# A change to a kernel

A Trainium2 kernel in raw Bass. Each change is traced through the code before it is run; then its result is given, and at the end why.

## The inputs

From the reference program:

~~~python
D_MODEL = 1024
BATCH = 1
SEQ = 512
DEPTH = 2
N_MIXERS = 2
N_CONV = (DEPTH + 1) // 2
N_ATTN = DEPTH // 2
CONV_WIDTH = 31
N_HEADS = 16
HEAD_DIM = D_MODEL // N_HEADS
BLOCK_Q = 128
PEER_HEADS = 8
PEER_DQ = 256
PEER_DQH = PEER_DQ // 2
N_KEYS = 128
N_EXPERTS = N_KEYS * N_KEYS
PEER_TOPK = 16
PEER_CHUNK = 128
ADA_CHUNKS = 6
EPS = 1e-6
kernel_name = 'hybrid_conv_stickbreak_peer_adaln'
_drawn_inputs = setup_inputs
def setup_inputs(seed: int = 0) -> dict:
    key = jax.random.key(seed)
    ks = jax.random.split(key, 24)
    D = D_MODEL
    n = jax.random.normal
    f = jnp.float32
    inv = D ** -0.5
    return {
        'x': n(ks[0], (BATCH, SEQ, D), f),
        'c': n(ks[1], (BATCH, D), f),
        'ada_w': n(ks[2], (DEPTH, D, ADA_CHUNKS * D), f) * (0.5 * inv),
        'ada_b': n(ks[3], (DEPTH, ADA_CHUNKS * D), f) * 0.01,
        'norm_mix_g': 1.0 + 0.02 * n(ks[4], (DEPTH, D), f),
        'norm_ffn_g': 1.0 + 0.02 * n(ks[5], (DEPTH, D), f),
        'cv_w_in': n(ks[6], (N_CONV, D, 2 * D), f) * inv,
        'cv_b_in': n(ks[7], (N_CONV, 2 * D), f) * 0.01,
        'cv_w_dw': n(ks[8], (N_CONV, CONV_WIDTH, D), f) * CONV_WIDTH ** -0.5,
        'cv_b_dw': n(ks[9], (N_CONV, D), f) * 0.01,
        'cv_ln_g': 1.0 + 0.02 * n(ks[10], (N_CONV, D), f),
        'cv_ln_b': n(ks[11], (N_CONV, D), f) * 0.01,
        'cv_w_out': n(ks[12], (N_CONV, D, D), f) * inv,
        'cv_b_out': n(ks[13], (N_CONV, D), f) * 0.01,
        'sb_w_qkv': n(ks[14], (N_ATTN, D, 3 * N_HEADS * HEAD_DIM), f) * inv,
        'sb_w_o': n(ks[15], (N_ATTN, N_HEADS * HEAD_DIM, D), f) * (N_HEADS * HEAD_DIM) ** -0.5,
        'pk_w_q': n(ks[16], (DEPTH, D, PEER_HEADS * PEER_DQ), f) * inv,
        'pk_keys': n(ks[17], (DEPTH, PEER_HEADS, 2, N_KEYS, PEER_DQH), f) * PEER_DQH ** -0.5,
        'pk_u': n(ks[18], (DEPTH, N_EXPERTS, D), f) * inv,
        'pk_v': n(ks[19], (DEPTH, N_EXPERTS, D), f),
        'final_g': 1.0 + 0.02 * n(ks[20], (D,), f),
    }
def setup_inputs(seed=0):
    import zlib
    import numpy as np
    out = dict(_drawn_inputs(seed))
    spreads = {}
    factors = {'norm_mix_g': 2.736,
     'cv_b_in': 4.221,
     'cv_b_dw': 3.205,
     'cv_ln_g': 2.922,
     'cv_ln_b': 4.126,
     'cv_b_out': 3.014,
     'final_g': 2.939}
    for name, (base, spread) in spreads.items():
        noise = np.random.default_rng([zlib.crc32(name.encode()), seed]).standard_normal(out[name].shape)
        drawn = base * np.exp(spread * noise) if base else spread * noise
        out[name] = __import__('jax').numpy.asarray(drawn.astype(out[name].dtype))
    for name, factor in factors.items():
        out[name] = (out[name] * factor).astype(out[name].dtype)
    return out
~~~

## The kernel

This version passes the check below. Parts that the changes do not touch are left out, as marked.

~~~python
from contextlib import ExitStack, contextmanager
import concourse.bass as bass
from concourse import mybir
F32 = mybir.dt.float32
I32 = mybir.dt.int32
U32 = mybir.dt.uint32
ALU = mybir.AluOpType
ACT = mybir.ActivationFunctionType
AX = mybir.AxisListType
P = 128
D = 1024
SEQ = 512
DEPTH = 2
KB = D // P
TILES = SEQ // P
HALF = 2 * P
WIDTH = 31
HEADS = 16
HD = D // HEADS
PAIRS = HEADS // 2
PH = 8
NK = 128
TOPK = 16
PICKS = PH * TOPK
EPS = 1e-6
LOWEST = -3.0e38
NC = 256
CHUNK = KB * NC
UR = 8
VR = 4
BATCH = 8
BATCHES = PICKS // BATCH
ROUNDS = 4
ROUND = NK // ROUNDS
GROUPS = ROUND
GROUP = HALF // GROUPS
PER_BATCH = NK // (2 * BATCHES)
EARLY = 4
COLS = {}
_at = 0
for _name, _n in (("c", KB), ("g_mix", DEPTH * KB), ("g_ffn", DEPTH * KB), ("b_in", 2 * KB), ("w_dw", KB * WIDTH),
                  ("b_dw", KB), ("ln_g", KB), ("ln_b", KB)):
    COLS[_name] = (_at, _n)
    _at += _n
N_COLS = _at
CHAIN = [("ada", 0, 0, 12), ("ada", 0, 1, 6),
# ... lines 47 to 52 left out
BASE = {}
# ... lines 54 to 57 left out
ADA_CHUNKS = 6 * D // NC
ADA_PART = ADA_CHUNKS // 2
ASIDE = 6
SH1, SC1, G1, SH2, SC2, G2 = range(0, ADA_CHUNKS, D // NC)
class Steps:
    def __init__(self, engine, sem, met):
        self.engine, self.sem, self.met, self.count, self.static = engine, sem, met, 0, 0
    def apart(self):
        self.engine.sem_inc(self.met, 1)
    def __call__(self, instruction):
        instruction.then_inc(self.sem, 1)
        self.count = self.count + 1
        self.static += 1
        self.engine.wait_ge(self.sem, self.count)
    def behind(self, instruction):
        instruction.then_inc(self.sem, 1)
        self.engine.wait_ge(self.sem, self.count)
        self.count = self.count + 1
        self.static += 1
    def free(self, instruction):
        instruction.then_inc(self.sem, 1)
        self.count = self.count + 1
        self.static += 1
    def settle(self):
        self.engine.wait_ge(self.sem, self.count)
    @contextmanager
    def loop(self, times, per):
        base, static = self.count, self.static
        with self.engine.Fori(0, times) as i:
            self.count = i * per + base
            yield i
            assert self.static - static == per, (self.static - static, per)
        self.count, self.static = base + times * per, static + times * per
assert GROUPS == ROUND and GROUP * ROUND <= 512 and BATCHES % 2 == 0
def build(nc, a, out):
    with ExitStack() as ctx:
        def sb(name, shape, dt=F32):
            return ctx.enter_context(nc.sbuf_tensor(name, shape, dt))
        def ps(name):
            return ctx.enter_context(nc.psum_tensor(name, [P, 512], F32))
        def sem(name):
            return ctx.enter_context(nc.semaphore(name))
        x = sb("x", [P, TILES, D])
        mod_rows = sb("mod_rows", [P, 3 * D])
        g1_row, sh2_row, sc2_row = (mod_rows[:, i * D:(i + 1) * D] for i in range(3))
        g2_row = sb("g2_row", [P, D])
        u_rows = sb("u_rows", [P, UR, D])
        v_rows = sb("v_rows", [P, VR, D])
        weights = sb("weights", [P, 2, CHUNK])
        h_rows = sb("h_rows", [P, 2, D])
        h_t = sb("h_t", [P, KB, HALF])
        scratch = sb("scratch", [P, 2 * D + 10 * NK])
        region = sb("region", [P, 2 * ROUND * HALF])
        cols = sb("cols", [P, N_COLS])
        mod_cols = sb("mod_cols", [P, 4, KB])
        c_act = sb("c_act", [P, KB])
        c_pad = sb("c_pad", [P, KB, 2 * ADA_CHUNKS - 1])
        ada_rows = sb("ada_rows", [ADA_CHUNKS, NC])
        ada_bias = sb("ada_bias", [ADA_CHUNKS, NC])
# ... lines 117 to 126 left out
        iota_keys = sb("iota_keys", [P, NK])
# ... lines 128 to 136 left out
        best = sb("best", [P, 2, TOPK])
        best_i = sb("best_i", [P, 2, TOPK], U32)
        place_i = sb("place_i", [P, 2, 2, TOPK], U32)
        place_f = sb("place_f", [P, 2, 2, TOPK])
        best_of = sb("best_of", [P, 2, 2, TOPK])
        pre_idx = sb("pre_idx", [P, 2, TOPK])
        best_all = sb("best_all", [P, 2, PH, TOPK])
        gate_sum = sb("gate_sum", [P, PH])
        gate_inv = sb("gate_inv", [P, PH])
        xn = scratch[:, 0:D]
        qs = scratch[:, D:2 * D].rearrange("p (s n) -> p s n", s=2)
        rankings = [scratch[:, 2 * D:], mod_rows[:, D:D + 10 * NK]]
        list_ = [r[:, 0:2 * NK].rearrange("p (c n) -> p c n", c=2) for r in rankings]
# ... lines 150 to 153 left out
        y_tmp = scratch[:, 2 * D + 512:3 * D]
        hot2 = scratch[:, 0:2 * GROUP * NK].rearrange("p (s t n) -> p s t n", s=2, t=GROUP)
        hot1 = scratch[:, 2 * GROUP * NK:2 * GROUP * (NK + ROUND)].rearrange("p (s t n) -> p s t n", s=2, t=GROUP)
        y = mod_rows[:, 0:D]
        pick_t = mod_rows[:, D:D + 3 * HALF].rearrange("p (m t) -> p m t", m=3)
        e_act = mod_rows[:, 2 * D:2 * D + 2 * HALF].rearrange("p (s t) -> p s t", s=2)
        aside = ([u_rows[:, i:i + 2, :].rearrange("p r n -> p (r n)") for i in range(0, UR, 2)] +
                 [v_rows[:, i:i + 2, :].rearrange("p r n -> p (r n)") for i in range(0, VR, 2)])[:ASIDE]
        sub_keys = u_rows[:, 0:2 * PH * NK // D, :].rearrange("p r n -> p (r n)")
        keys_t = region[:, 0:4096].rearrange("p (k t) -> p k t", k=KB)
        values = region[:, 4096:8192].rearrange("p (t n) -> p t n", t=TILES)
        q_t = region[:, 8192:10240].rearrange("p (k t) -> p k t", k=KB)
        beta = region[:, 10240:12288].rearrange("p (e t n) -> p e t n", e=2, t=2)
# ... lines 167 to 169 left out
        PAST = WIDTH - 1
        u_t = region[:, 0:KB * (PAST + HALF)].rearrange("p (k t) -> p k t", k=KB)
        c_t = region[:, 2288:4336].rearrange("p (k t) -> p k t", k=KB)
        c_sq = region[:, 4336:6384].rearrange("p (k t) -> p k t", k=KB)
        gate_sig = region[:, 6384:6896].rearrange("p (s t) -> p s t", s=2)
        ln_rstd = region[:, 6896:7152]
        b_out_row = region[:, 7168:8192]
        g_ffn_row = region[:, 15360:16384]
        final_row = region[:, 0:1024]
        gates_t = region[:, :].rearrange("p (g i t) -> p g i t", g=2, t=HALF)
        out_e = [ps(f"out_e{i}") for i in range(4)]
        acc = [ps("acc0"), ps("acc1")]
        mid = [ps("mid0"), ps("mid1")]
        zed = [out_e[0:2], out_e[2:4]]
        def col(name, i=None, n=1):
            at, size = COLS[name]
            return cols[:, at:at + size] if i is None else cols[:, bass.ds(i + at, n)]
# ... lines 187 to 207 left out
        u_used, v_used = sem("u_used"), sem("v_used")
# ... lines 209 to 211 left out
        picks_t_full, picks_t_ready, hots_ready, gates_full, gates_ready = map(
            sem, ("picks_t_full", "picks_t_ready", "hots_ready", "gates_full", "gates_ready"))
        e_dots_full, e_gelu_ready, e_act_ready, vtab_used, e_out_full = map(
            sem, ("e_dots_full", "e_gelu_ready", "e_act_ready", "vtab_used", "e_out_full"))
        act_steps, dve_steps, pool_steps = sem("act_steps"), sem("dve_steps"), sem("pool_steps")
        pool_waits_met, dve_waits_met = sem("pool_waits_met"), sem("dve_waits_met")
        out_ready, stored = sem("out_ready"), sem("stored")
        CREDIT = 2
        U_CREDIT, V_CREDIT = BATCH, BATCH
        def acc_done(stage, l, h):
            return CREDIT + BASE[stage, l, h] + {s[:3]: s[3] for s in CHAIN}[stage, l, h]
        def half_no(l, h):
            return 2 * l + h
        def norm_no(l, h, which, tt):
            return (half_no(l, h) * 2 + which) * 2 + tt
        N_NORMS = 4 * 2 * DEPTH
        PK = {(l, h): half_no(l, h) * 8 for l in range(DEPTH) for h in range(2)}
        halves = [slice(0, KB // 2), slice(KB // 2, KB)]
        block = ctx.enter_context(nc.Block())
        def dense_no(l, g, i=0):
            return (l * ROUNDS + g) * ROUND + i
        ORDER = [("ada", 0, 0), ("ada", 0, 1), ("mix", 0, 0), ("sel", 0, 0), ("ada", 1, 0), ("mix", 0, 1),
# ... lines 234 to 236 left out
        def _(sp):
# ... lines 238 to 242 left out
            def tables(l, before):
                def block_in(i, s, first):
                    n = i + dense_no(l, 0)
                    sp.wait_ge(*((acc_full, before - 1 + s) if first else (e_dots_full, n - 1)))
                    sp.dma_start(weights[:, s, 0:D], a["u_t"][bass.ds(i + l * NK, 1), :, :].rearrange("a p n -> p (a n)")
                                 ).then_inc(utab_in[s], 16)
                    if not first:
                        sp.wait_ge(vtab_used, n - 1)
                    sp.dma_start(weights[:, s, D:2 * D], a["pk_v"][bass.ds((i + l * NK) * NK, NK), :]).then_inc(vtab_in[s], 16)
                for s in range(2):
                    block_in(s, s, True)
# ... lines 254 to 260 left out
                def load(i, s, free, value):
                    if free is not None:
                        sp.wait_ge(free, value)
                    sp.dma_start(weights[:, s, :], source[bass.ds(i, 1), :, :].rearrange("a p n -> p (a n)")
                                 ).then_inc(weights_in[s], 16)
# ... lines 266 to 327 left out
            def stage_indices(q, b, par, dst):
                steps(nc.gpsimd.tensor_copy(idx_now[:, dst, par, :], pick_idx[:, q % 2, bass.ds(b * BATCH, BATCH)]))
            def u_row(q, b, par, r):
                pool.wait_ge(u_used, (b + q * BATCHES) * BATCH + (r + 1 + U_CREDIT - UR))
                steps.apart()
                nc.gpsimd.indirect_dma_start(u_rows[:, r, :], None, a["pk_u"], bass.IndirectOffsetOnAxis(
                    ap=idx_now[:, 0, par, r:r + 1], axis=0)).then_inc(u_in[r], 16)
            def v_row(q, b, par, r):
                pool.wait_ge(v_used, (b + q * BATCHES) * BATCH + (r + 1 + V_CREDIT - VR))
                steps.apart()
                nc.gpsimd.indirect_dma_start(v_rows[:, r % VR, :], None, a["pk_v"], bass.IndirectOffsetOnAxis(
                    ap=idx_now[:, 1, par, r:r + 1], axis=0)).then_inc(v_in[r % VR], 16)
            def indices(q, b, par, dst):
                pool.wait_ge(*((u_used, (b + q * BATCHES) * BATCH + (1 + U_CREDIT - BATCH)) if dst == 0 else
                               (v_used, (b + q * BATCHES) * BATCH + (1 + V_CREDIT - BATCH))))
                steps.apart()
                stage_indices(q, b, par, dst)
            def both(q, b, par, after):
                indices(q, b, par, 1)
                if after:
                    indices(*after, 1 - par, 0)
                for r in range(BATCH):
                    if after:
                        u_row(*after, 1 - par, r)
                    v_row(q, b, par, r)
# ... lines 353 to 365 left out
        def _(pe):
# ... lines 367 to 370 left out
            def chunks(stage, l, h, product):
                base = BASE[stage, l, h]
                count = {c[:3]: c[3] for c in CHAIN}[stage, l, h]
                with pe.Fori(0, count // 2) as i:
                    for s in range(2):
                        pe.wait_ge(weights_in[s], i * 16 + (base // 2 + 1) * 16)
                        pe.wait_ge(acc_free, i * 2 + (base + s + 1))
                        product(s, i).then_inc(acc_full, 1)
            def by_token(lhs):
                def product(s, i):
                    for tt in range(2):
                        for k in range(KB):
                            last = nc.tensor.matmul(acc[s][:, tt * NC:(tt + 1) * NC], lhs(k, tt),
                                                    weights[:, s, k * NC:(k + 1) * NC], start=k == 0, stop=k == KB - 1)
                    return last
                return product
            def by_channel(s, i):
                for c in range(2):
                    for k in range(KB):
                        last = nc.tensor.matmul(acc[s][:, c * HALF:(c + 1) * HALF],
                                                weights[:, s, k * NC + c * P:k * NC + (c + 1) * P], h_t[:, k, :],
                                                start=k == 0, stop=k == KB - 1)
                return last
            def norm(l, h, which):
                for tt in range(2):
                    n = norm_no(l, h, which, tt)
                    pe.wait_ge(xn_ready, n + 1)
                    if n:
                        pe.wait_ge(h_t_ready, n)
                    for g in range(2):
                        for j in range(4):
                            k = 4 * g + j
                            last = nc.tensor.transpose(mid[g][:, j * P:(j + 1) * P], xn[:, k * P:(k + 1) * P], ident[:, :])
                        last.then_inc(xn_t_full, 1)
# ... lines 405 to 429 left out
            def spread_columns(l):
                pe.wait_ge(ada_ready, l + 1)
                for c in range(2):
                    last = nc.tensor.matmul(mid[0][:, c * ADA_CHUNKS:(c + 1) * ADA_CHUNKS], ada_rows[:, c * P:(c + 1) * P],
                                            ident[0:ADA_CHUNKS, 0:ADA_CHUNKS], start=True, stop=True)
                last.then_inc(cols_full, 1)
            def spread_rows(l):
                if l:
                    pe.wait_ge(x_peer, 4 * l)
                for m, first in enumerate((G1, SH2, SC2, G2)):
                    for c in range(D // NC):
                        if m >= 2 and c % 2 == 0:
                            pe.wait_ge(rows_ready, 8 * l + 2 * (m - 2) + c // 2 + 1)
                        pick = ident[0:ADA_CHUNKS, first + c:first + c + 1].to_broadcast([ADA_CHUNKS, P])
                        last = nc.tensor.matmul(out_e[2 * (m % 2) + c // 2][:, c % 2 * NC:(c % 2 + 1) * NC], pick, ada_rows[:, :],
                                                start=True, stop=True)
                        if c % 2:
                            last.then_inc(rows_full, 1)
# ... lines 448 to 485 left out
                def keys_seen(tt):
                    return (2 * h + tt + 1) * P
                def logits(head, tt):
                    p, e = head // 2, head % 2
                    unit = (h * HEADS + head) * 2 + tt
                    if unit >= 4:
                        pe.wait_ge(sigs_ready, unit - 3)
                    nc.tensor.matmul(zed[e][tt][:, 0:keys_seen(tt)], q_t[e * HD:(e + 1) * HD, p, tt * P:(tt + 1) * P],
                                     keys_t[e * HD:(e + 1) * HD, p, 0:keys_seen(tt)], start=True, stop=True
                                     ).then_inc(z_full, 1)
# ... lines 496 to 521 left out
            def select(l, h):
# ... lines 523 to 525 left out
                def score(s, i):
                    n = i + PK[l, h]
                    pe.wait_ge(acc_free, i + (base + CREDIT + 1))
                    pe.wait_ge(scores_ready, n + 1)
                    for tt in range(2):
                        for c in range(2):
                            at = tt * 2 * NK + c * NK
                            last = nc.tensor.matmul(mid[s][:, at:at + NK], qs[:, s, c * HALF + tt * P:c * HALF + (tt + 1) * P],
                                                    sub_keys[:, bass.ds(i * (2 * NK) + c * NK, NK)], start=True, stop=True)
                    last.then_inc(scores_full, 1)
                def project(i, s):
                    pe.wait_ge(weights_in[s], i * 16 + (base // 2 + 1) * 16)
                    pe.wait_ge(acc_free, i * 2 + (base + s + 1))
                    by_channel(s, i).then_inc(acc_full, 1)
# ... lines 540 to 550 left out
            def peer(l):
# ... lines 552 to 561 left out
                for c in range(4):
                    nc.tensor.matmul(out_e[c][:, :], zero_row[0:1, :], zero_row[0:1, 0:1].to_broadcast([1, 512]), start=True, stop=False)
                def gates_group(i, s):
                    n = i * 2 + (l * ROUNDS * GROUPS + s)
                    pe.wait_ge(hots_ready, n + 1)
                    pe.wait_ge(gates_ready, n + 1)
                    for t in range(GROUP):
                        last = nc.tensor.matmul(mid[s][:, t * ROUND:(t + 1) * ROUND], hot2[:, s, t, :], hot1[:, s, t, :],
                                                start=True, stop=True)
                    last.then_inc(gates_full, 1)
                def u_block(pair, s):
                    pe.wait_ge(utab_in[s], pair * 16 + (dense_no(l, 0) // 2 + 1) * 16)
                    n = pair * 2 + (dense_no(l, 0) + s)
                    if type(n) is not int or n >= 2:
                        pe.wait_ge(e_gelu_ready, n - 1)
                    for k in range(KB):
                        last = nc.tensor.matmul(acc[s][:, 0:HALF], weights[:, s, k * P:(k + 1) * P], h_t[:, k, :],
                                                start=k == 0, stop=k == KB - 1)
                    last.then_inc(e_dots_full, 1)
                def v_block(pair, s):
                    pe.wait_ge(vtab_in[s], pair * 16 + (dense_no(l, 0) // 2 + 1) * 16)
                    pe.wait_ge(e_act_ready, pair * 2 + (dense_no(l, 0) + s + 1))
                    for tt in range(2):
                        for c in range(2):
                            last = nc.tensor.matmul(out_e[2 * tt + c][:, :], e_act[:, s, tt * P:(tt + 1) * P],
                                                    weights[:, s, D + c * 512:D + (c + 1) * 512], start=False, stop=False)
                    last.then_inc(vtab_used, 1)
                u_block(0, 0)
                with pe.Fori(0, GROUPS // 2) as i:
                    for s in range(2):
                        gates_group(i, s)
                with pe.Fori(0, (ROUNDS - 1) * ROUND // 2) as pair:
                    for s in range(2):
                        u_block(pair + s, 1 - s)
                        gates_group(pair + GROUPS // 2, s)
                        v_block(pair, s)
                with pe.Fori((ROUNDS - 1) * ROUND // 2, NK // 2 - 1) as pair:
                    for s in range(2):
                        u_block(pair + s, 1 - s)
                        v_block(pair, s)
                u_block(NK // 2 - 1, 1)
                v_block(NK // 2 - 1, 0)
# ... lines 604 to 623 left out
        def _(act):
# ... lines 625 to 628 left out
            def roots(n, t, xn_free):
                if xn_free:
                    act.wait_ge(*xn_free)
                for tt in range(2):
                    steps(nc.scalar.activation(xn[:, :], x[:, t + tt, :], ACT.Square, accum_out=sumsq[:, tt:tt + 1]))
                nc.scalar.activation(root[:, :], sumsq[:, :], ACT.Sqrt, scale=1.0 / D, bias=eps_col[:, :]).then_inc(root_ready, 1)
                act.wait_ge(rstd_ready, n + 1)
            def scaled(t):
                nc.scalar.activation(xn[:, :], x[:, t, :], ACT.Copy, scale=rstd[:, t % 2:t % 2 + 1]).then_inc(xn_ready, 1)
            def norm(l, h, which):
                if which:
# ... lines 640 to 678 left out
            def attention(h):
                base = BASE["qkv", 1, h]
                for kind in range(3):
                    with act.Fori(0, 2) as i:
                        for s in range(2):
# ... lines 684 to 689 left out
                            else:
                                to = values[:, 2 * h:2 * h + 2, bass.ds(i * (2 * NC) + s * NC, NC)]
                            nc.scalar.activation(to, two, ACT.Copy).then_inc(acc_free, 1)
                if h:
                    exps(1, 0)
                act.wait_ge(picks_ready, TILES + 2 * h)
                def sigmoids(head, e):
                    for tt in range(2):
                        n = (2 * h + tt + 1) * P
                        act.wait_ge(z_full, (head + h * HEADS) * 2 + (tt + 1))
                        for to, sign in ((stay, -1), (beta, 1)):
                            last = nc.scalar.activation(to[:, e, tt, 0:n], zed[e][tt][:, 0:n], ACT.Sigmoid, scale=sign * HD ** -0.5)
                        last.then_inc(sigs_ready, 1)
                def head_out(head, p, e, more):
                    if more:
                        sigmoids(head + 1, 1 - e)
                    for tt in range(2):
                        n = (2 * h + tt + 1) * P
                        act.wait_ge(a_t_full, (head + h * HEADS) * 2 + (tt + 1))
                        nc.scalar.activation(a_t[:, e, 0:n // P, tt * P:(tt + 1) * P],
                                             acc[tt][:, 0:n].rearrange("p (j q) -> p j q", q=P), ACT.Copy).then_inc(a_t_ready, 1)
                    act.wait_ge(o_full, head + (h * HEADS + 1))
                    nc.scalar.activation(q_t[e * HD:(e + 1) * HD, bass.ds(p, 1), :],
                                         mid[e][e * HD:(e + 1) * HD, 0:HALF].unsqueeze(1), ACT.Copy).then_inc(o_ready, 1)
                sigmoids(0, 0)
                with act.Fori(0, PAIRS - 1) as p:
# ... lines 716 to 719 left out
            def select(l, h):
# ... lines 721 to 723 left out
                def take_q(i, s):
                    act.wait_ge(acc_full, i + (base + 1))
                    nc.scalar.activation(qs[:, s, :], acc[s][:, :], ACT.Copy).then_inc(acc_free, 1)
                def take_scores(i, s):
                    act.wait_ge(scores_full, i + (PK[l, h] + 1))
                    nc.scalar.activation(scores[:, :, bass.ds(i * (2 * NK), 2 * NK)],
                                         mid[s][:, :].rearrange("p (t n) -> p t n", t=2), ACT.Copy).then_inc(scores_ready, 1)
                take_q(0, 0)
                with act.Fori(0, 3) as i:
# ... lines 733 to 739 left out
            def exps(l, h):
                for tt in range(2):
                    j = 2 * half_no(l, h) + tt
                    act.wait_ge(best_ready, j + 1)
                    nc.scalar.activation(pick_gate[:, h, tt, :], pick_gate[:, h, tt, :], ACT.Exp).then_inc(exp_ready, 1)
            def row_gelu(q, b):
                act.wait_ge(dots_ready, b + (q * BATCHES + 1))
                at = bass.ds(b * BATCH, BATCH)
                nc.scalar.activation(acts[:, at], dots[:, at], ACT.Gelu).then_inc(gelu_ready, 1)
            def peer(l):
                act.wait_ge(picks_t_full, l + 1)
                nc.scalar.activation(pick_t[:, 0:2, :].rearrange("p m t -> p (m t)"), mid[0][:, :], ACT.Copy)
                nc.scalar.activation(pick_t[:, 2, :], mid[1][:, 0:HALF], ACT.Copy).then_inc(picks_t_ready, 1)
                def take_gates(g, i, s):
                    act.wait_ge(gates_full, i * 2 + ((l * ROUNDS + g) * GROUPS + s + 1))
                    nc.scalar.activation(gates_t[:, g % 2, :, bass.ds(i * (2 * GROUP) + s * GROUP, GROUP)],
                                         mid[s][:, 0:GROUP * ROUND].rearrange("p (t i) -> p i t", t=GROUP), ACT.Copy
                                         ).then_inc(gates_ready, 1)
                with act.Fori(0, GROUPS // 2) as i:
                    for s in range(2):
                        take_gates(0, i, s)
                row_gelu(2 * l, 0)
                for g in range(ROUNDS):
                    q, first = 2 * l + g // 2, g % 2 * (BATCHES // 2)
                    if g:
                        act.wait_ge(e_act_ready, dense_no(l, g))
                    def blocks(b):
                        for n in range(PER_BATCH):
                            act.wait_ge(e_dots_full, b * PER_BATCH + (dense_no(l, g) + n + 1))
                            nc.scalar.activation(e_act[:, n % 2, :], acc[n % 2][:, 0:HALF], ACT.Gelu).then_inc(e_gelu_ready, 1)
                            if g + 1 < ROUNDS:
                                take_gates(g + 1, b * (PER_BATCH // 2) + n // 2, n % 2)
                    if g % 2 == 0:
                        with act.Fori(0, BATCHES // 2) as b:
                            blocks(b)
                            row_gelu(q, b + 1)
                    else:
                        with act.Fori(0, BATCHES // 2 - 1) as b:
                            blocks(b)
                            row_gelu(q, b + (first + 1))
                        blocks(BATCHES // 2 - 1)
                        if q % 2 == 0:
                            row_gelu(q + 1, 0)
            def final():
                for t in range(TILES):
                    act.wait_ge(x_peer, 2 * TILES - (2 if t < 2 else 0))
                    if t % 2 == 0:
                        roots((N_NORMS + t) // 2, t, (out_ready, t) if t else None)
                    else:
                        act.wait_ge(out_ready, t)
                    scaled(t)
            def ada(l):
                act.wait_ge(*((acc_full, BASE["ada", l, 1] + ADA_PART) if l else (aside_used, 1)))
                nc.scalar.activation(ada_rows[:, :], out_e[0][0:ADA_CHUNKS, 0:NC], ACT.Copy).then_inc(ada_taken, 1)
            for what, *at in ORDER:
                if what == "ada" and at[1]:
# ... lines 796 to 811 left out
        def _(dve):
# ... lines 813 to 817 left out
            def reciprocal_root(n):
                dve.wait_ge(root_ready, n + 1)
                nc.vector.reciprocal(rstd[:, :], root[:, :]).then_inc(rstd_ready, 1)
            def ada(l):
                if l == 0:
                    dve.wait_ge(c_silu_ready, 1)
                    steps(nc.vector.memset(c_pad[:, :, :], 0.0))
                    nc.vector.tensor_copy(c_pad[:, :, ADA_CHUNKS - 1:ADA_CHUNKS], c_act[:, :].unsqueeze(2)).then_inc(c_pad_ready, 1)
                dve.wait_ge(ada_taken, l + 1)
                dve.wait_ge(bias_in, 16 * (l + 1))
                tt_op(ada_rows[:, :], ada_rows[:, :], ada_bias[:, :], ALU.add).then_inc(ada_ready, 1)
            def spread_columns(l):
                dve.wait_ge(cols_full, l + 1)
                columns = mid[0][:, 0:2 * ADA_CHUNKS].rearrange("p (c m k) -> p m k c", c=2, m=6)
                for to, m in ((0, 0), (2, 3)):
                    for r in range(2):
                        steps(nc.vector.tensor_copy(mod_cols[:, to + r, :].rearrange("p (k c) -> p k c", c=2), columns[:, m + r]))
                at = l * KB
                steps(stt_op(out=mod_cols[:, 1, :], in0=mod_cols[:, 1, :], scalar=1.0, in1=col("g_mix", at, KB),
                             op0=ALU.add, op1=ALU.mult))
                stt_op(out=mod_cols[:, 3, :], in0=mod_cols[:, 3, :], scalar=1.0, in1=col("g_ffn", at, KB),
                       op0=ALU.add, op1=ALU.mult).then_inc(mod_ready, 1)
            def spread_rows(l):
                rows = [g1_row, sh2_row, sc2_row, g2_row]
                for i in range(8):
                    dve.wait_ge(rows_full, 8 * l + i + 1)
                    nc.vector.tensor_copy(rows[i // 2][:, i % 2 * 512:(i % 2 + 1) * 512], out_e[i % 4][:, :]).then_inc(rows_ready, 1)
                dve.wait_ge(rows_ready, 8 * (l + 1))
                if l == 0:
                    dve.wait_ge(b_out_in, 16)
                    steps(tt_op(b_out_row, b_out_row, g1_row, ALU.mult))
                dve.wait_ge(g_ffn_in, 16 * (l + 1))
                stt_op(out=sc2_row, in0=sc2_row, scalar=1.0, in1=g_ffn_row, op0=ALU.add, op1=ALU.mult).then_inc(rows_done, 1)
                dve.wait_ge(rows_done, l + 1)
            def norm(l, h, which):
                reciprocal_root(norm_no(l, h, which, 0) // 2)
                if which and h == 0:
                    for tt in range(2):
                        n = norm_no(l, h, which, tt)
                        dve.wait_ge(xn_ready, n + 1)
                        steps(tt_op(h_rows[:, tt, :], xn[:, :], sc2_row, ALU.mult))
                        tt_op(h_rows[:, tt, :], h_rows[:, tt, :], sh2_row, ALU.add).then_inc(h_rows_ready, 1)
            def residual(l, h):
                base = BASE["out", l, h]
                with steps.loop(2, 2) as i:
                    for s in range(2):
                        dve.wait_ge(acc_full, i * 2 + (base + s + 1))
                        at = bass.ds(i * (2 * NC) + s * NC, NC)
                        both = y_tmp[:, :].rearrange("p (t n) -> p t n", t=2)
                        steps(tt_op(both, acc[s][:, :].rearrange("p (t n) -> p t n", t=2),
                                    g1_row[:, at].unsqueeze(1).to_broadcast([P, 2, NC]), ALU.mult))
                        to = x[:, 2 * h:2 * h + 2, at]
                        tt_op(to, to, both, ALU.add).then_inc(acc_free, 1)
                        dve.wait_ge(acc_free, i * 2 + (base + CREDIT + s + 1))
# ... lines 872 to 932 left out
            def select(l, h):
# ... lines 934 to 937 left out
                    def both(step, *at):
                        for tt in range(2):
                            steps.behind(step(tt, *at))
                    def both_apart(step, *at):
                        for tt in range(2):
                            steps.apart()
                            steps.behind(step(tt, *at))
# ... lines 945 to 984 left out
                for first, heads in ((0, EARLY), (EARLY, PH - EARLY)) if h == 0 else ((0, PH),):
                    with steps.loop(heads // 2, 4 * (27 - h)) as i:
                        for n in range(2):
                            dve.wait_ge(scores_ready, i * 2 + (first + n + PK[l, h] + 1 + CREDIT))
                            rank(i * 2 + (first + n))
                    if h == 0 and first == 0:
# ... lines 991 to 1002 left out
            def u_dot(q, b, r):
                dve.wait_ge(u_in[r], (b + q * BATCHES) * 16 + 16)
                stt_op(out=u_rows[:, r, :], in0=u_rows[:, r, :], scalar=1.0, in1=h_rows[:, q % 2, :], op0=ALU.mult, op1=ALU.mult,
                       accum_out=dots[:, bass.ds(b * BATCH + r, 1)]).then_inc(u_used, 1)
            def dots_done(q, b):
                dve.wait_ge(u_used, (b + q * BATCHES) * BATCH + (BATCH + U_CREDIT))
                dve.sem_inc(dots_ready, 1)
            def weigh(q, b):
                dve.wait_ge(gelu_ready, b + (q * BATCHES + 1))
                at = bass.ds(b * BATCH, BATCH)
                tt_op(acts[:, at], acts[:, at], pick_gate[:, 0, q % 2, at], ALU.mult).then_inc(acts_ready, 1)
                dve.wait_ge(acts_ready, b + (q * BATCHES + 1))
            def v_add(q, b, r):
                n = (b + q * BATCHES) * BATCH + r
                dve.wait_ge(v_in[r % VR], (b + q * BATCHES) * (16 * BATCH // VR) + 16 * (r // VR + 1))
                dve.wait_ge(v_used, n + V_CREDIT)
                stt_op(out=y[:, :], in0=v_rows[:, r % VR, :], scalar=acts[:, bass.ds(b * BATCH + r, 1)], in1=y[:, :],
                       op0=ALU.mult, op1=ALU.add).then_inc(v_used, 1)
            def add_peer(source, t, c):
                half = slice(c * 512, (c + 1) * 512)
                steps(tt_op(y_tmp[:, :], source, g2_row[:, half], ALU.mult))
                steps(tt_op(x[:, t, half], x[:, t, half], y_tmp[:, :], ALU.add))
            def peer(l):
                dve.wait_ge(picks_t_ready, l + 1)
                def hots(g, i, s):
                    dve.wait_ge(gates_ready, i * 2 + ((l * ROUNDS + g) * GROUPS + s + 1))
                    for t in range(GROUP):
                        token = i * (2 * GROUP) + (s * GROUP + t)
                        ts_op(hot2[:, s, t, :], iota_keys[:, :], pick_t[:, 1, bass.ds(token, 1)],
                              pick_t[:, 2, bass.ds(token, 1)], ALU.is_equal, ALU.mult)
                    wide = [P, GROUP, ROUND]
                    steps(tt_op(hot1[:, s, :, :], iota_keys[:, g * ROUND:(g + 1) * ROUND].unsqueeze(1).to_broadcast(wide),
                                pick_t[:, 0, bass.ds(i * (2 * GROUP) + s * GROUP, GROUP)].unsqueeze(2).to_broadcast(wide),
                                ALU.is_equal))
                    dve.sem_inc(hots_ready, 1)
                dve.wait_ge(h_rows_ready, 2 * l + 2)
                pairs = GROUPS // 2 // BATCH
                for r in range(BATCH):
                    with steps.loop(pairs, 2) as i:
                        for s in range(2):
                            hots(0, i + r * pairs, s)
                    u_dot(2 * l, 0, r)
                dots_done(2 * l, 0)
                for g in range(ROUNDS):
                    q, first = 2 * l + g // 2, g % 2 * (BATCHES // 2)
                    if g % 2 == 0:
                        steps(nc.vector.memset(y[:, :], 0.0))
                    dve.wait_ge(gates_ready, (l * ROUNDS + g + 1) * GROUPS + CREDIT)
                    def four(b, after):
                        weigh(q, b + first)
                        for n in range(PER_BATCH):
                            dve.wait_ge(e_gelu_ready, b * PER_BATCH + (dense_no(l, g) + n + 1))
                            tt_op(e_act[:, n % 2, :], e_act[:, n % 2, :],
                                  region[:, bass.ds(b * (PER_BATCH * HALF) + (g % 2 * ROUND + n) * HALF, HALF)], ALU.mult
                                  ).then_inc(e_act_ready, 1)
                            if g + 1 < ROUNDS:
                                hots(g + 1, b * (PER_BATCH // 2) + n // 2, n % 2)
                            for r in range(n * BATCH // PER_BATCH, (n + 1) * BATCH // PER_BATCH):
                                if after:
                                    u_dot(*after, r)
                                v_add(q, b + first, r)
                        if after:
                            dots_done(*after)
                    per = PER_BATCH if g + 1 < ROUNDS else 0
                    if g % 2 == 0:
                        with steps.loop(BATCHES // 2, per) as b:
                            four(b, (q, b + 1))
                    else:
                        with steps.loop(BATCHES // 2 - 1, per) as b:
                            four(b, (q, b + (first + 1)))
                        four(BATCHES // 2 - 1, (q + 1, 0) if q % 2 == 0 else None)
                        dve.wait_ge(v_used, (q + 1) * PICKS + V_CREDIT)
                        for c in range(2):
                            add_peer(y[:, c * 512:(c + 1) * 512], q % 2, c)
                dve.sem_inc(x_peer, 2)
                dve.wait_ge(e_out_full, l + 1)
                for tt in range(2):
                    for c in range(2):
                        steps.behind(tt_op(y_tmps[:, c, :], out_e[2 * tt + c][:, :], g2_row[:, c * 512:(c + 1) * 512], ALU.mult))
                    for c in range(2):
# ... lines 1083 to 1086 left out
            def final():
                dve.wait_ge(final_in, 16)
                for t in range(TILES):
                    if t % 2 == 0:
                        reciprocal_root((N_NORMS + t) // 2)
                    dve.wait_ge(xn_ready, N_NORMS + t + 1)
                    tt_op(x[:, t, :], xn[:, :], final_row, ALU.mult).then_inc(out_ready, 1)
            for what, *at in ORDER:
                if what == "ada" and at[1]:
# ... lines 1096 to 1109 left out
def kernel(**inputs):
# ... lines 1111 to 1114 left out
    def chunked(w):
        n = w.shape[1]
        return np.ascontiguousarray(w.reshape(KB, P, n // NC, NC).transpose(2, 1, 0, 3)).reshape(n // NC, P, CHUNK)
    def column(v):
        return v.reshape(-1, P).T
# ... lines 1120 to 1137 left out
    for name, array in arrays.items():
        array = np.ascontiguousarray(array)
        feeds[f"in_{name}"] = array
        aps[name] = nc.dram_tensor(f"in_{name}", array.shape, mybir.dt.from_np(array.dtype), kind="ExternalInput").ap()
    out = nc.dram_tensor("out", (SEQ, D), F32, kind="ExternalOutput").ap()
# ... lines 1143 to 1146 left out
~~~

## The check

Each version is built for the chip and then run in the instruction-level simulator with its race detector on. The run must end, and the outputs must be finite and agree with the reference within bounds. A version can fail by a data race, a semaphore race, a deadlock, NaN or inf, wrong values, a read of memory that it has not written, or a refusal by the build. The simulator fills memory that was never written with NaN and refuses most reads of bytes that still belong to an earlier tile.

## Change 1, to the kernel above

~~~diff
--- before.py
+++ after.py
@@ -30,10 +30,12 @@
 VR = 4
 BATCH = 8
 BATCHES = PICKS // BATCH
-ROUNDS = 4
+ROUNDS = 2
 ROUND = NK // ROUNDS
-GROUPS = ROUND
-GROUP = HALF // GROUPS
+GROUP = 8
+GROUPS = HALF // GROUP
+SPARE = 2
+QUAD = 4
 PER_BATCH = NK // (2 * BATCHES)
 EARLY = 4
 COLS = {}
@@ -88,7 +90,7 @@
             yield i
             assert self.static - static == per, (self.static - static, per)
         self.count, self.static = base + times * per, static + times * per
-assert GROUPS == ROUND and GROUP * ROUND <= 512 and BATCHES % 2 == 0
+assert GROUP * ROUND <= 512 and BATCHES % 2 == 0 and SPARE * QUAD == GROUP and QUAD * ROUND == HALF
 def build(nc, a, out):
     with ExitStack() as ctx:
         def sb(name, shape, dt=F32):
@@ -107,7 +109,7 @@
         h_rows = sb("h_rows", [P, 2, D])
         h_t = sb("h_t", [P, KB, HALF])
         scratch = sb("scratch", [P, 2 * D + 10 * NK])
-        region = sb("region", [P, 2 * ROUND * HALF])
+        region = sb("region", [P, (SPARE + ROUND) * HALF])
         cols = sb("cols", [P, N_COLS])
         mod_cols = sb("mod_cols", [P, 4, KB])
         c_act = sb("c_act", [P, KB])
@@ -140,7 +142,6 @@
         place_f = sb("place_f", [P, 2, 2, TOPK])
         best_of = sb("best_of", [P, 2, 2, TOPK])
         pre_idx = sb("pre_idx", [P, 2, TOPK])
-        best_all = sb("best_all", [P, 2, PH, TOPK])
         gate_sum = sb("gate_sum", [P, PH])
         gate_inv = sb("gate_inv", [P, PH])
         xn = scratch[:, 0:D]
@@ -157,6 +158,7 @@
         y = mod_rows[:, 0:D]
         pick_t = mod_rows[:, D:D + 3 * HALF].rearrange("p (m t) -> p m t", m=3)
         e_act = mod_rows[:, 2 * D:2 * D + 2 * HALF].rearrange("p (s t) -> p s t", s=2)
+        best_all = mod_rows[:, 2 * D + 2 * HALF:2 * D + 2 * HALF + 2 * PICKS].rearrange("p (t h k) -> p t h k", t=2, h=PH)
         aside = ([u_rows[:, i:i + 2, :].rearrange("p r n -> p (r n)") for i in range(0, UR, 2)] +
                  [v_rows[:, i:i + 2, :].rearrange("p r n -> p (r n)") for i in range(0, VR, 2)])[:ASIDE]
         sub_keys = u_rows[:, 0:2 * PH * NK // D, :].rearrange("p r n -> p (r n)")
@@ -176,7 +178,8 @@
         b_out_row = region[:, 7168:8192]
         g_ffn_row = region[:, 15360:16384]
         final_row = region[:, 0:1024]
-        gates_t = region[:, :].rearrange("p (g i t) -> p g i t", g=2, t=HALF)
+        gates_0 = region[:, SPARE * HALF:].rearrange("p (i t) -> p i t", t=HALF)
+        gates_1 = region[:, 0:ROUND * HALF].rearrange("p (q i r) -> p q i r", i=ROUND, r=QUAD)
         out_e = [ps(f"out_e{i}") for i in range(4)]
         acc = [ps("acc0"), ps("acc1")]
         mid = [ps("mid0"), ps("mid1")]
@@ -590,11 +593,13 @@
                 with pe.Fori(0, GROUPS // 2) as i:
                     for s in range(2):
                         gates_group(i, s)
-                with pe.Fori(0, (ROUNDS - 1) * ROUND // 2) as pair:
-                    for s in range(2):
-                        u_block(pair + s, 1 - s)
-                        gates_group(pair + GROUPS // 2, s)
-                        v_block(pair, s)
+                with pe.Fori(0, ROUND // 4) as i:
+                    for n in range(2):
+                        u_block(i * 2 + n, 1)
+                        gates_group(i + GROUPS // 2, n)
+                        v_block(i * 2 + n, 0)
+                        u_block(i * 2 + (n + 1), 0)
+                        v_block(i * 2 + n, 1)
                 with pe.Fori((ROUNDS - 1) * ROUND // 2, NK // 2 - 1) as pair:
                     for s in range(2):
                         u_block(pair + s, 1 - s)
@@ -752,34 +757,33 @@
                 nc.scalar.activation(pick_t[:, 2, :], mid[1][:, 0:HALF], ACT.Copy).then_inc(picks_t_ready, 1)
                 def take_gates(g, i, s):
                     act.wait_ge(gates_full, i * 2 + ((l * ROUNDS + g) * GROUPS + s + 1))
-                    nc.scalar.activation(gates_t[:, g % 2, :, bass.ds(i * (2 * GROUP) + s * GROUP, GROUP)],
-                                         mid[s][:, 0:GROUP * ROUND].rearrange("p (t i) -> p i t", t=GROUP), ACT.Copy
-                                         ).then_inc(gates_ready, 1)
+                    if g == 0:
+                        nc.scalar.activation(gates_0[:, :, bass.ds(i * (2 * GROUP) + s * GROUP, GROUP)],
+                                             mid[s][:, :].rearrange("p (t i) -> p i t", t=GROUP), ACT.Copy
+                                             ).then_inc(gates_ready, 1)
+                    else:
+                        act.wait_ge(e_act_ready, i * 4 + (dense_no(l, 0) + 2 * s + 1))
+                        nc.scalar.activation(gates_1[:, bass.ds(i * (2 * SPARE) + s * SPARE, SPARE), :, :],
+                                             mid[s][:, :].rearrange("p (q r i) -> p q i r", q=SPARE, r=QUAD), ACT.Copy
+                                             ).then_inc(gates_ready, 1)
                 with act.Fori(0, GROUPS // 2) as i:
                     for s in range(2):
                         take_gates(0, i, s)
                 row_gelu(2 * l, 0)
                 for g in range(ROUNDS):
-                    q, first = 2 * l + g // 2, g % 2 * (BATCHES // 2)
-                    if g:
-                        act.wait_ge(e_act_ready, dense_no(l, g))
+                    q = 2 * l + g
                     def blocks(b):
                         for n in range(PER_BATCH):
                             act.wait_ge(e_dots_full, b * PER_BATCH + (dense_no(l, g) + n + 1))
                             nc.scalar.activation(e_act[:, n % 2, :], acc[n % 2][:, 0:HALF], ACT.Gelu).then_inc(e_gelu_ready, 1)
-                            if g + 1 < ROUNDS:
-                                take_gates(g + 1, b * (PER_BATCH // 2) + n // 2, n % 2)
-                    if g % 2 == 0:
-                        with act.Fori(0, BATCHES // 2) as b:
-                            blocks(b)
-                            row_gelu(q, b + 1)
-                    else:
-                        with act.Fori(0, BATCHES // 2 - 1) as b:
-                            blocks(b)
-                            row_gelu(q, b + (first + 1))
-                        blocks(BATCHES // 2 - 1)
-                        if q % 2 == 0:
-                            row_gelu(q + 1, 0)
+                            if g == 0 and n % 2:
+                                take_gates(1, b, n // 2)
+                    with act.Fori(0, BATCHES - 1) as b:
+                        blocks(b)
+                        row_gelu(q, b + 1)
+                    blocks(BATCHES - 1)
+                    if g == 0:
+                        row_gelu(q + 1, 0)
             def final():
                 for t in range(TILES):
                     act.wait_ge(x_peer, 2 * TILES - (2 if t < 2 else 0))
@@ -1026,15 +1030,14 @@
                 dve.wait_ge(picks_t_ready, l + 1)
                 def hots(g, i, s):
                     dve.wait_ge(gates_ready, i * 2 + ((l * ROUNDS + g) * GROUPS + s + 1))
-                    for t in range(GROUP):
-                        token = i * (2 * GROUP) + (s * GROUP + t)
-                        ts_op(hot2[:, s, t, :], iota_keys[:, :], pick_t[:, 1, bass.ds(token, 1)],
-                              pick_t[:, 2, bass.ds(token, 1)], ALU.is_equal, ALU.mult)
+                    tokens = bass.ds(i * (2 * GROUP) + s * GROUP, GROUP)
                     wide = [P, GROUP, ROUND]
+                    full = [P, GROUP, NK]
                     steps(tt_op(hot1[:, s, :, :], iota_keys[:, g * ROUND:(g + 1) * ROUND].unsqueeze(1).to_broadcast(wide),
-                                pick_t[:, 0, bass.ds(i * (2 * GROUP) + s * GROUP, GROUP)].unsqueeze(2).to_broadcast(wide),
-                                ALU.is_equal))
-                    dve.sem_inc(hots_ready, 1)
+                                pick_t[:, 0, tokens].unsqueeze(2).to_broadcast(wide), ALU.is_equal))
+                    tt_op(hot1[:, s, :, :], hot1[:, s, :, :], pick_t[:, 2, tokens].unsqueeze(2).to_broadcast(wide), ALU.mult)
+                    tt_op(hot2[:, s, :, :], iota_keys[:, :].unsqueeze(1).to_broadcast(full),
+                          pick_t[:, 1, tokens].unsqueeze(2).to_broadcast(full), ALU.is_equal).then_inc(hots_ready, 1)
                 dve.wait_ge(h_rows_ready, 2 * l + 2)
                 pairs = GROUPS // 2 // BATCH
                 for r in range(BATCH):
@@ -1044,36 +1047,34 @@
                     u_dot(2 * l, 0, r)
                 dots_done(2 * l, 0)
                 for g in range(ROUNDS):
-                    q, first = 2 * l + g // 2, g % 2 * (BATCHES // 2)
-                    if g % 2 == 0:
-                        steps(nc.vector.memset(y[:, :], 0.0))
+                    q = 2 * l + g
+                    steps(nc.vector.memset(y[:, :], 0.0))
                     dve.wait_ge(gates_ready, (l * ROUNDS + g + 1) * GROUPS + CREDIT)
                     def four(b, after):
-                        weigh(q, b + first)
+                        weigh(q, b)
                         for n in range(PER_BATCH):
+                            e_now = e_act[:, n % 2, :]
+                            if g == 0:
+                                gate = region[:, bass.ds(b * (PER_BATCH * HALF) + (SPARE + n) * HALF, HALF)]
+                            else:
+                                gate = gates_1[:, :, bass.ds(b * PER_BATCH + n, 1), :]
+                                e_now = e_now.rearrange("p (q r) -> p q r", r=QUAD).unsqueeze(2)
                             dve.wait_ge(e_gelu_ready, b * PER_BATCH + (dense_no(l, g) + n + 1))
-                            tt_op(e_act[:, n % 2, :], e_act[:, n % 2, :],
-                                  region[:, bass.ds(b * (PER_BATCH * HALF) + (g % 2 * ROUND + n) * HALF, HALF)], ALU.mult
-                                  ).then_inc(e_act_ready, 1)
-                            if g + 1 < ROUNDS:
-                                hots(g + 1, b * (PER_BATCH // 2) + n // 2, n % 2)
+                            tt_op(e_now, e_now, gate, ALU.mult).then_inc(e_act_ready, 1)
+                            if g == 0 and n % 2 == 0:
+                                hots(1, b, n // 2)
                             for r in range(n * BATCH // PER_BATCH, (n + 1) * BATCH // PER_BATCH):
                                 if after:
                                     u_dot(*after, r)
-                                v_add(q, b + first, r)
+                                v_add(q, b, r)
                         if after:
                             dots_done(*after)
-                    per = PER_BATCH if g + 1 < ROUNDS else 0
-                    if g % 2 == 0:
-                        with steps.loop(BATCHES // 2, per) as b:
-                            four(b, (q, b + 1))
-                    else:
-                        with steps.loop(BATCHES // 2 - 1, per) as b:
-                            four(b, (q, b + (first + 1)))
-                        four(BATCHES // 2 - 1, (q + 1, 0) if q % 2 == 0 else None)
-                        dve.wait_ge(v_used, (q + 1) * PICKS + V_CREDIT)
-                        for c in range(2):
-                            add_peer(y[:, c * 512:(c + 1) * 512], q % 2, c)
+                    with steps.loop(BATCHES - 1, PER_BATCH // 2 if g == 0 else 0) as b:
+                        four(b, (q, b + 1))
+                    four(BATCHES - 1, (q + 1, 0) if g == 0 else None)
+                    dve.wait_ge(v_used, (q + 1) * PICKS + V_CREDIT)
+                    for c in range(2):
+                        add_peer(y[:, c * 512:(c + 1) * 512], g, c)
                 dve.sem_inc(x_peer, 2)
                 dve.wait_ge(e_out_full, l + 1)
                 for tt in range(2):
~~~

### Trace

1. The diff, hunk by hunk.
 - Constants: ROUNDS 2, ROUND 64, GROUP 8, GROUPS 32, SPARE 2, QUAD 4. PER_BATCH stays 4 and BATCHES 16.
 - `region` grows from 16384 to (2+64)*256 = 16896 floats. `best_all` leaves its own tensor for `mod_rows`.
 - `gates_t` becomes `gates_0` (blocks at offset 512) and `gates_1` (quads from offset 0).
 - PE: the round 0 loop puts one `gates_group` between every two blocks; banks mid[0], mid[1].
 - ACT: `take_gates` gets two layouts and a wait on `e_act_ready`; the wait at the start of later rounds goes.
 - DVE `hots`: three wide operations replace eight `ts_op` and one `tt_op`; `hots_ready` now rides on the last.
 - DVE rounds: one round per token tile, `add_peer` at the end of each.
 - Views whose size follows ROUND without an edit: `hot1` and `hot2` in `scratch`.

2. Sizes. The assertion holds: 8*64 = 512, 2*4 = 8, 4*64 = 256. `region` adds 2048 B a partition and the lost `best_all` gives back 1024 B, so growth is 1 KiB; the total cannot be formed from the printed lines. `best_all` in `mod_rows` is 2560:2816, clear of rankings[1] (1024:2304), `pick_t` (1024:1792) and `e_act` (2048:2560). It lies in `sc2_row`, which the printed `norm` reads only for `which and h == 0`; rankings[1] already lands on `sc2_row` too. Its users are in left-out lines of select.

3. Does a take of round 1 overwrite a gate block still needed? Quad k covers region[k*256 : (k+1)*256], where `gates_0` block k-2 lived. `take_gates(1, i, s)` writes quads 4i+2s and 4i+2s+1, hence blocks 4i+2s-2 and 4i+2s-1. It waits for `e_act_ready` at 4i+2s+1, that is, block 4i+2s multiplied. First trip i=0, s=0: quads 0, 1 fall on the spare. Last, i=15, s=1: quads 62, 63 on blocks 60, 61, wait 63. Closed with one block to spare.

4. Can that wait deadlock? ACT at n=1 has already issued gelus 4b and 4b+1. DVE multiplies block 4b on gelu 4b, then runs hots(1, b, 0), whose wait asks for group 2b-2 of the round taken (CREDIT 2). PE runs u_block 4b+1, then the gates group, which needs those hots. ACT then takes it. For n=3 the same runs with block 4b+2 and s=1, where DVE issues the hots at n=2. Each link points to earlier work; no cycle.

5. PE loop counts. `Fori(0, 16)`: u_blocks 1, 2, 3, 4 for i=0, with v_blocks 0 to 3; the last trip does u_blocks 61 to 64 and v_blocks 60 to 63. The next loop begins at pair 32 with u_block(32, 1) = block 65 and v_block 64. Nothing is missed. Slot reuse of `e_act`: u_block j+2 stands after v_block j, and gelu j+2 waits for its `e_dots_full`. Gate numbers run 32 + 2i + n, matching `hots_ready` and `gates_full`.

6. Layouts. `gates_1` on `mid` reads "(q r i) -> q i r" with strides 256, 1, 64, matching t*ROUND + i with t = 4q + r. The DVE operand is [P, 64, 1, 4] on both sides, token 4q + r. hot1 now carries the gate and hot2 is the plain one-hot, so the product is unchanged. Each VectorE operand is in SBUF; ScalarE takes one PSUM input.

7. `hots` ordering. The compare into hot1 is waited by `steps`; the multiply has no increment of its own, then the hot2 compare increments `hots_ready`. The Trainium skill, on PSUM, calls the VectorE queue strict FIFO, and the older code likewise left the hot2 writes to be covered by a later operation. `steps` counts: two per loop trip in the first eight loops (`loop(pairs, 2)`, pairs 2), two per `four` in round 0 (PER_BATCH//2), none in round 1. The assertion in `loop` agrees.

8. What do the enlarged one-hots cover? hot2 = scratch[0 : 2*8*128] = 0:2048. hot1 = scratch[2048 : 2*8*192] = 2048:3072. Slot s=1 of hot1 is 2560:3072. `y_tmp = scratch[:, 2 * D + 512:3 * D]` is also 2560:3072. With ROUND 32, hot1 ended at 2560, just where `y_tmp` begins. So hot1[:, 1] and `y_tmp` are now the same bytes.

9. Who uses `y_tmp` while hot1 slot 1 is live? `add_peer` writes it in `steps(tt_op(y_tmp[:, :], source, g2_row[:, half], ALU.mult))`, now after round 0. The last hots of that round is hots(1, 15, 1), issued by DVE at b=15, n=2. PE reads it in gates_group(31, 1), number 63 for l=0. Does anything order that read before the write?

10. DVE after hots(1, 15, 1): u_dot and v_add for r=4, 5; wait `e_gelu_ready` 64; multiply block 63; u_dot and v_add for r=6, 7; dots_done; wait `v_used`; add_peer. Gelu 64 comes from `e_dots_full` 64, raised by u_block(31, 1) = block 63. In the PE loop that u_block is written before `gates_group(i + GROUPS // 2, n)`, so its increment says nothing of the group. On ACT, gelu 63 is issued before take_gates(1, 15, 1).

11. Other paths from PE to DVE: `u_in` and `v_in` come from Pool's gathers, which printed code gates on `u_used` and `v_used`, both raised by DVE. `weigh(0, 15)` waits for row_gelu(0, 15), which follows blocks(14), so it reaches only group 61. `gelu_ready` for (q+1, 0) is waited on only in round 1. The wait that would cover group 63, `dve.wait_ge(gates_ready, (l * ROUNDS + g + 1) * GROUPS + CREDIT)` with g=1, stands after add_peer of g=0. The read of hot1[:, 1] by TensorE and the write of `y_tmp` by VectorE are therefore unordered. In time PE may well finish first, since DVE has four long row operations between; no semaphore says so. add_peer after round 1 has no hots beside it.

12. Remaining places. `final_row` lies in region[0:1024], which round 1 of the gates now occupies to the end; the load's wait is among left-out sp lines, so it is not judged. The y memset at g=1 follows waited steps. The `y_tmps` view is left out.

13. Weighing: counts, layouts and the sliding gate buffer close. The overlap of hot1 slot 1 with `y_tmp` at the end of round 0 does not, and is present in each layer on every schedule as a missing order. A detector that follows orderings should report a race between the DVE write and PE's read; only a detector that looks at actual times could let it through. The forecast is a data race.

Verdict before the run: it fails with a data race (chance of passing: 14 in 100).

### Result

The version failed with a data race.

~~~text
RaceCondition: Single-core race (core 0)
WRITE(scratch) without proper synchronization with prior op READ(scratch) which is PE instruction #2479, but this WRITE is only synchronized with PE instructions through #2478.
Prior Instruction I-3931 :  PE Matmult wait:S[gates_ready]>=R[PE_tmp_3927] out=[dt.float32@mid1_set:[[512, 128], [1, 64]]] in=[dt.float32@scratch_set+2560:[[3328, 128], [1, 64]], dt.float32@scratch_set+1024:[[3328, 128], [1, 128]]] start_tensor_calc=True stop_tensor_calc=True tile_size=(128, 128) tile_position=(0, 0) 
Current Instruction I-11874 : DVE TensorTensor wait:S[v_used]>=136 out=[dt.float32@scratch_set+2560:[[3328, 128], [1, 512]]] in=[dt.float32@mod_rows_set:[[3072, 128], [1, 512]], dt.float32@g2_row_set:[[1024, 128], [1, 512]]] op=AluOpType.mult  update:S[dve_steps]++1
~~~

## Trying a fix

Steps 8 to 11 found it: PE's gates_group(31, 1) reads scratch+2560, `hot1[:, 1]`; the DVE write into `y_tmp` waits only for v_used>=136. PE #2479 therefore lacks an edge. Repair must wait for take_gates(1, 15, 1) before add_peer; one wait serves both layers.

~~~diff
--- before.py
+++ after.py
@@ -1074,4 +1074,5 @@
                     four(BATCHES - 1, (q + 1, 0) if g == 0 else None)
                     dve.wait_ge(v_used, (q + 1) * PICKS + V_CREDIT)
+                    dve.wait_ge(gates_ready, (l + 1) * ROUNDS * GROUPS + CREDIT)
                     for c in range(2):
                         add_peer(y[:, c * 512:(c + 1) * 512], g, c)
~~~

The wait asks for 66 in layer 0 and 130 in layer 1. That last `gates_ready` follows `gates_full` and so PE's read. ACT needs `e_act_ready` 63 of layer 0's blocks for it, which DVE has already issued, so no cycle appears; after round 1 the count is already met. The remaining risk is a hidden fault in left-out loads of `final_row` and `g_ffn_row`, whose places in `region` now hold other gates. Chance of passing: 77 in 100.

The patched version passed the check.

The pass bears out the missing order and shows no further fault in this check; the patched version was not run on a chip. The wait cures the fault. `add_peer` of the first round now comes after the last take of gates; the next round's existing wait asks for the same count, and in that round the new wait is already met. The try's "must" is too strict: a wait for `gates_full` at `(l + 1) * ROUNDS * GROUPS` would put the write behind PE's read as well.

## Why change 1 failed

The message states the rule: a write needs an order behind an earlier read of the same bytes by another engine. The Trainium skill's overview calls unsynchronised access by independent engines to one memory a real hazard. Disjoint bytes protected these accesses before the change. A chip could corrupt the gates; the work between gelu 64 and the write may well hide it, and no chip was run.

The trace in hindsight. The forecast was right. Steps 8 to 11 decided it, and their search for an order holds. One detail is false: step 1 lists `hot2` among the views whose size follows ROUND, and step 8 speaks of enlarged one-hots, but `hot2` depends on GROUP, which is 8 before and after, and keeps 0:2048; only `hot1` grows. The forecast does not rest on it.

Step 7 rests on VectorE's FIFO order for the unsignalled multiply into `hot1`; the patched version keeps those lines and passes the check, which says nothing of the chip. Steps 2 and 12 left `best_all` and `final_row` to lines not printed; the patched version's pass closes both for the check. Step 13's allowance for a detector that looks at actual times is settled: the detector of this check reported the missing order.

To carry over. When a constant that sizes views of a shared scratch tensor changes, recompute the end of every view and compare it with its neighbours; for each new overlap, check that the overwritten value is no longer needed, and find the order between each two accesses of the same bytes of which at least one is a write.
